# A change to a kernel

A Trainium2 kernel in raw Bass. Each change is traced through the code before it is run; then its result is given, and at the end why.

## The inputs

From the reference program:

~~~python
D_MODEL = 1024
BATCH = 1
SEQ = 2048
DEPTH = 2
N_A_LAYERS = DEPTH // 2
N_B_LAYERS = DEPTH - N_A_LAYERS
A_HEADS = 8
A_DK = 128
A_DV = 128
A_QK = A_HEADS * A_DK
A_V = A_HEADS * A_DV
A_CONV = 4
A_CONV_CH = 2 * A_QK + A_V
A_CHUNK = 64
A_IN = 2 * A_QK + 2 * A_V + 2 * A_HEADS
B_HEADS = 16
B_DH = 64
B_W = B_HEADS * B_DH
B_BLOCK = 128
B_IN = 2 * B_W
KV_IN = 2 * B_W + B_HEADS
NORM_EPS = 1e-6
kernel_name = "yoco_gdn_fox_sandwich_adaln"
_drawn_inputs = setup_inputs
def setup_inputs(seed: int = 0) -> dict:
    key = jax.random.key(seed)
    ks = iter(jax.random.split(key, 40))
    D = D_MODEL
    na, nb = N_A_LAYERS, N_B_LAYERS
    def nrm(shape, scale):
        return scale * jax.random.normal(next(ks), shape, jnp.float32)
    x = nrm((BATCH, SEQ, D), 1.0)
    c = nrm((BATCH, D), 1.0)
    a_mod_w = nrm((na, D, 3 * D), 0.5 * D ** -0.5)
    a_mod_b = nrm((na, 3 * D), 0.02)
    a_pre_g = 1.0 + nrm((na, D), 0.05)
    a_post_g = 1.0 + nrm((na, D), 0.05)
    a_w_in = nrm((na, D, A_IN), D ** -0.5)
    a_conv_w = nrm((na, A_CONV, A_CONV_CH), A_CONV ** -0.5)
    a_a_log = jnp.log(jax.random.uniform(next(ks), (na, A_HEADS), jnp.float32, 1.0, 16.0))
    dt = jnp.exp(jax.random.uniform(next(ks), (na, A_HEADS), jnp.float32, math.log(1e-3), math.log(0.1)))
    a_dt_bias = dt + jnp.log(-jnp.expm1(-dt))
    a_o_gain = 1.0 + nrm((na, A_DV), 0.05)
    a_w_out = nrm((na, A_V, D), A_V ** -0.5)
    kv_mod_w = nrm((D, 2 * D), 0.5 * D ** -0.5)
    kv_mod_b = nrm((2 * D,), 0.02)
    kv_norm_g = 1.0 + nrm((D,), 0.05)
    kv_w = jnp.concatenate([nrm((D, 2 * B_W), D ** -0.5), nrm((D, B_HEADS), 0.1 * D ** -0.5)], axis=1)
    kv_b_f = jax.random.uniform(next(ks), (B_HEADS,), jnp.float32, 1.0, 6.0)
    b_mod_w = nrm((nb, D, 3 * D), 0.5 * D ** -0.5)
    b_mod_b = nrm((nb, 3 * D), 0.02)
    b_pre_g = 1.0 + nrm((nb, D), 0.05)
    b_post_g = 1.0 + nrm((nb, D), 0.05)
    b_w_in = nrm((nb, D, B_IN), D ** -0.5)
    b_w_out = nrm((nb, B_W, D), B_W ** -0.5)
    return {"x": x, "c": c,
            "a_mod_w": a_mod_w, "a_mod_b": a_mod_b, "a_pre_g": a_pre_g, "a_post_g": a_post_g,
            "a_w_in": a_w_in, "a_conv_w": a_conv_w, "a_a_log": a_a_log, "a_dt_bias": a_dt_bias,
            "a_o_gain": a_o_gain, "a_w_out": a_w_out,
            "kv_mod_w": kv_mod_w, "kv_mod_b": kv_mod_b, "kv_norm_g": kv_norm_g, "kv_w": kv_w,
            "kv_b_f": kv_b_f,
            "b_mod_w": b_mod_w, "b_mod_b": b_mod_b, "b_pre_g": b_pre_g, "b_post_g": b_post_g,
            "b_w_in": b_w_in, "b_w_out": b_w_out}
def setup_inputs(seed=0):
    import zlib
    import numpy as np
    out = dict(_drawn_inputs(seed))
    spreads = {}
    factors = {'a_post_g': 3.306,
     'a_o_gain': 3.317,
     'kv_mod_b': 3.79,
     'kv_norm_g': 4.288,
     'b_mod_b': 2.873,
     'b_pre_g': 3.5,
     'b_post_g': 3.694}
    for name, (base, spread) in spreads.items():
        noise = np.random.default_rng([zlib.crc32(name.encode()), seed]).standard_normal(out[name].shape)
        drawn = base * np.exp(spread * noise) if base else spread * noise
        out[name] = __import__('jax').numpy.asarray(drawn.astype(out[name].dtype))
    for name, factor in factors.items():
        out[name] = (out[name] * factor).astype(out[name].dtype)
    return out
~~~

## The kernel

This version passes the check below. Parts that the changes do not touch are left out, as marked.

~~~python
import itertools
import math
from contextlib import ExitStack
import concourse.bass as bass
from concourse import mybir
F32 = mybir.dt.float32
F32R = mybir.dt.float32r
BF16 = mybir.dt.bfloat16
U8 = mybir.dt.uint8
ALU = mybir.AluOpType
ACT = mybir.ActivationFunctionType
AX = mybir.AxisListType
P = 128
# ... lines 14 to 16 left out
BLK = 512
NB = SEQ // BLK
NT = SEQ // P
AH = 8
# ... lines 21 to 23 left out
BIG = 1.0e30
class Stage:
# ... lines 26 to 34 left out
    def sb(self, name, shape, dt=F32):
        return self.ctx.enter_context(self.nc.sbuf_tensor(f"{self.name}_{name}", shape, dt))
    def ps(self, name, shape, dt=F32):
        return self.ctx.enter_context(self.nc.psum_tensor(f"{self.name}_{name}", shape, dt))
    def sem(self, name):
        self.sems.append(self.nc.alloc_semaphore(f"{self.name}_{name}"))
        return self.sems[-1]
    def pool_sem(self, name):
        return self.nc.alloc_semaphore(f"{self.name}_{name}")
    def block(self):
        return self.ctx.enter_context(self.nc.Block())
class Steps:
    def __init__(self, eng, sem):
        self.eng, self.sem, self.base, self.n = eng, sem, 0, 0
    def restart(self, base):
        self.base, self.n = base, 0
# ... lines 51 to 53 left out
    def wait(self):
        self.eng.wait_ge(self.sem, self.base + self.n)
def make_identity(pool, ident, sem):
    pool.memset(ident, 0.0).then_inc(sem, 1)
    pool.wait_ge(sem, 1)
    pool.affine_select(out=ident, in_=ident, compare_op=ALU.not_equal, fill=1.0, base=0,
                       pattern=[[-1, P]], channel_multiplier=1).then_inc(sem, 1)
class Modulated:
    def __init__(self, st, s_xnT, s_mod, gain, shift_at, scale_at, scratch):
        self.st, self.nc = st, st.nc
# ... lines 64 to 78 left out
    def load(self, sp, parts):
        for m in parts:
            n, k = m // KC, m % KC
            if m >= self.n_slots:
                sp.wait_ge(self.made, m - self.n_slots + 1)
            sp.dma_start(self.slots[m % self.n_slots], self.src[k * P:(k + 1) * P, n * BLK:(n + 1) * BLK])\
              .then_inc(self.x_in[m % self.n_slots], 16)
# ... lines 86 to 120 left out
class Mark:
    def __init__(self, st, name, per=1):
        self.sem, self.per = st.sem(name), per
    def done(self, ins):
        return ins.then_inc(self.sem, 1)
    def wait(self, eng, rnd, part=0):
        if rnd >= 0:
            eng.wait_ge(self.sem, rnd * self.per + part + 1)
HG = AH // 2
NC = SEQ // P
SB = 32
# ... lines 132 to 141 left out
def deltanet_projection(nc, x, c_cols, mods, s_mod, a_pre_g, a_w_in, a_conv_w, gate_cols, s_qkv, s_z, s_abT, s_G, s_cols, s_qh, s_PT, s_D,
                        s_X, s_B5, s_B6):
    QK, V = 2 * AH, AH
    QW, QS = D // 4, P // 4
    TILES = QK + 2 * V
    FIRST = QK + 2
# ... lines 148 to 150 left out
    def kind(T):
        return "qk" if T < QK else "v" if T < QK + V else "z"
    def step(T, n):
        return (T - FIRST) * NB + n
    with Stage(nc, "pa") as st:
# ... lines 156 to 187 left out
        bank_full, bank_free = Mark(st, "bank_full", NB), Mark(st, "bank_free", NB)
        convolved, silu_done, squared, summed, rooted, scaled = (Mark(st, n) for n in (
# ... lines 190 to 197 left out
        abs_ok, e_ok, eg_ok, qh_ok = Mark(st, "abs_ok"), Mark(st, "e_ok", 2), Mark(st, "eg_ok", 2), Mark(st, "qh_ok", 2)
        gram_ok, qkg_ok, b_ok, pt_ok, masked = (Mark(st, n, 2) for n in ("gram_ok", "qkg_ok", "b_ok", "pt_ok", "masked"))
        xt_ok, begun_half, begun = Mark(st, "xt_ok"), Mark(st, "begun_half"), Mark(st, "begun")
# ... lines 201 to 213 left out
        def mod_summed_at(T):
            return (T - 3) // 2 if T % 2 and 3 <= T < 3 + 2 * len(later) else None
# ... lines 216 to 218 left out
        def _(sp):
            def load_x(i):
                if i >= len(xs):
                    sp.wait_ge(turned_x, KC * (i // 4 - 1))
                sp.dma_start(xs[i % len(xs)], x[i * P:(i + 1) * P, :]).then_inc(x_in[i % len(xs)], 16)
# ... lines 224 to 230 left out
            for i in range(4):
                load_x(i)
# ... lines 233 to 238 left out
            for i in range(4, 8):
                load_x(i)
            sp.dma_start(wab, a_w_in[:, 4 * D:4 * D + 2 * AH].rearrange("(k p) f -> p k f", p=P)).then_inc(ab_in, 16)
            sp.dma_start(wraw[:, :, :], weights(0)).then_inc(w_first, 16)
            for i in range(8, NT):
                load_x(i)
# ... lines 245 to 290 left out
            sp.wait_ge(stored, 16 * QK)
# ... lines 292 to 299 left out
            for c in range(NC):
# ... lines 301 to 305 left out
                masked.wait(sp, c, 1)
# ... lines 307 to 322 left out
        def _(pool):
# ... lines 324 to 326 left out
            g.affine_select(out=ident[:, :], in_=ident[:, :], compare_op=ALU.not_equal, fill=1.0, base=0,
                            pattern=[[-1, P]], channel_multiplier=1).then_inc(ident_ok, 1)
# ... lines 329 to 336 left out
            def mask_products(c):
                for q in range(2):
                    pt_ok.wait(pool, c, q)
                    x = PT[:, group(q)]
                    masked.done(g.affine_select(out=x, in_=x, compare_op=ALU.is_ge, fill=0.0, base=0, pattern=[[0, HG], [1, P]],
                                                channel_multiplier=-1))
            def begin_batch(b):
                pool.wait_ge(bd_in, 16 * (b + 1))
                xt_ok.wait(pool, b - 1)
                begun_half.done(g.affine_select(out=X[:, :, :], in_=Bd[:, :, :], compare_op=ALU.is_gt, fill=0.0, base=0,
                                                pattern=[[1, SB], [-1, SB]], channel_multiplier=0))
                begun_half.wait(pool, b)
                begun.done(g.affine_select(out=X[:, :, :], in_=X[:, :, :], compare_op=ALU.not_equal, fill=1.0, base=0,
                                           pattern=[[1, SB], [-1, SB]], channel_multiplier=0))
# ... lines 351 to 371 left out
            for T in range(QK):
# ... lines 373 to 376 left out
            for T in range(QK, TILES + 1):
                for n in range(NB):
                    if n == 0 and T > QK and kind(T - 1) == "z":
                        bank_free.wait(pool, T - 1, NB - 1)
                        pool.dma_start(s_z[:, :, T - 1 - QK - V].rearrange("c p j -> p c j"), chunk_major(ybuf[:, 3:])).then_inc(late_stored, 16)
                    if n == 2 and T > QK and kind(T - 1) == "v":
# ... lines 383 to 391 left out
            pool.wait_ge(late_stored, 16 * (TILES - QK))
        @block.tensor
        def _(pe):
# ... lines 395 to 441 left out
            pe.wait_ge(consts_set, 1)
            pe.wait_ge(ab_split, 1)
            pe.wait_ge(w_split, 1)
            for n in range(NB):
                pe.wait_ge(h_made, (n + 1) * KC)
                passes(n, 1).then_inc(ab_full, 1)
                pe.wait_ge(ab_free, n + 1)
                bank_full.done(passes(n, 0))
                if n < 2:
                    for m in range((n + 2) * KC, (n + 3) * KC):
                        turn(m)
            for T in range(TILES):
                if T:
                    pe.wait_ge(w_split, T + 1)
                for n in range(NB):
                    if T:
                        bank_free.wait(pe, T - 1, n)
                        bank_full.done(passes(n, T % 2))
                    if n == 1 and mod_summed_at(T) is not None:
                        pe.wait_ge(mod_step, KC * (mod_summed_at(T) + 1))
                        rooted.wait(pe, T - 2)
# ... lines 463 to 471 stand in the diff
                        summed.done(ins)
                    if T == QK + 1 and n == 0:
                        pe.wait_ge(gates_dve, 13)
                        rooted.wait(pe, QK - 1)
                        for m, x in enumerate((negg, nbeta, beta, nbeg, ekg, egl)):
                            ins = nc.tensor.transpose(norm[:, m // 4, (m % 4) * P:(m % 4 + 1) * P], x, ident[:, :])
                        ins.then_inc(turned, 1)
                    q = step(T, n)
                    if q == 0:
                        pe.wait_ge(nn_ok, 3)
                    if q >= 0 and q % 3 == 0 and q // 3 < NC:
                        gram(q // 3)
        @block.vector
        def _(dve):
            v = nc.vector
            steps = Steps(dve, dve_step)
            v.memset(ones[:, :], 1.0).then_inc(consts_set, 1)
            v.memset(w_high[:, 1].bitcast(F32), 0.0)
            v.memset(w_low[:, 1].bitcast(F32), 0.0)
            v.memset(eps[:, :], EPS)
            v.memset(lnscale[:, :], math.log(SCALE))
# ... lines 493 to 503 left out
            def convolve(T):
# ... lines 505 to 509 left out
                if T > QK:
                    dve.wait_ge(late_stored, 16 * (T - QK))
# ... lines 512 to 623 left out
            for T in range(TILES + 1):
                for n in range(NB):
                    q = step(T, n)
                    if n == NB - 1 and T < TILES:
                        bank_full.wait(dve, T, n)
                        split_next(T)
                        if 1 <= T <= QK:
# ... lines 631 to 634 left out
                        if T == QK - 2:
                            gates_first()
                            gates_second()
                    if T == QK + 1 and n == 1:
# ... lines 639 to 645 left out
        def _(act):
# ... lines 647 to 661 left out
            def decays(c):
                s = c % 2
                act.wait_ge(gb_in[s], 16 * (c // 2 + 1))
                if c == 0:
                    act.wait_ge(nn_ok, 1)
                    act.wait_ge(stored, 16 * QK)
# ... lines 668 to 708 left out
            keep_ab(0)
            root_x(3)
            modulate(2)
            keep_ab(1)
            modulate(3)
            keep_ab(2)
            keep_ab(3)
            for T in range(TILES):
                for n in range(NB):
                    bank_full.wait(act, T, n)
                    if n == 0:
                        if kind(T) != "z" or T == QK + V:
                            convolved.wait(act, T - 1)
                        else:
                            act.wait_ge(late_stored, 16 * (T - QK))
                    bank_free.done(a.activation(ybuf[:, 3 + n * BLK:3 + (n + 1) * BLK], y[:, n], ACT.Silu if kind(T) == "z" else ACT.Copy))
                    if n == 1 and mod_summed_at(T) is not None:
                        p = mod_summed_at(T)
                        act.wait_ge(mod_summed, p + 1)
                        if p:
                            act.wait_ge(mod_stored, 16 * p)
                        a.activation(mrow, norm[0:1, 0:2].rearrange("p a b -> p (a b)"), ACT.Copy).then_inc(mod_copied, 1)
# ... lines 731 to 737 stand in the diff
                        rooted.done(a.activation(sq[:, :], sq[:, :], ACT.Exp, scale=-0.5))
                    q = step(T, n)
                    if q >= -2 and (q + 2) % 3 == 0 and (q + 2) // 3 < NC:
                        decays((q + 2) // 3)
                if kind(T) != "z":
                    convolved.wait(act, T)
                    if T < QK:
                        if T:
                            act.wait_ge(stored, 16 * T)
                        silu_done.done(a.activation(sil[:, :], acc[:, :], ACT.Silu))
                        silu_done.wait(act, T)
                        scaled.wait(act, T - 1)
                        squared.done(a.activation(sq[:, :], sil[:, :], ACT.Square))
                    else:
                        silu_done.done(a.activation(acc[:, :], acc[:, :], ACT.Silu))
                if T == QK - 2:
                    gates_first()
class Event:
    def __init__(self, st, name, per=2, credit=0):
        self.sem, self.per, self.credit = st.sem(name), per, credit
    def wait(self, eng, rnd, part, back=0):
        value = rnd * self.per + (part + 1 + self.credit - back * self.per)
        assert not isinstance(value, int) or value > 0
        eng.wait_ge(self.sem, value)
    def done(self, ins):
        return ins.then_inc(self.sem, 1)
    def give_credit(self, eng):
        if self.credit:
            eng.sem_inc(self.sem, self.credit)
def delta_rule(nc, s_qkv, s_z, s_cols, s_qh, s_PT, s_X, s_B5, s_B6, o_gain, s_uT):
    C = P
    with Stage(nc, "dr") as st:
# ... lines 770 to 779 left out
        R, VN, S, sq, rt, U = (st.sb(n, [P, AH, C]) for n in ("R", "VN", "S", "sq", "rt", "U"))
# ... lines 781 to 784 left out
        mark = lambda name, per=1: Mark(st, name, per)
# ... lines 786 to 796 left out
        def _(sp):
# ... lines 798 to 847 left out
        def _(pool):
# ... lines 849 to 852 left out
            g.affine_select(out=ident[:, :], in_=ident[:, :], compare_op=ALU.not_equal, fill=1.0, base=0,
                            pattern=[[-1, P]], channel_multiplier=1).then_inc(pool_set, 1)
            pool.wait_ge(dve_set, 3)
            def spread(to, of, mask, n):
                return g.tensor_tensor(to.rearrange("p q (b j) -> p q b j", b=n), of.unsqueeze(2).to_broadcast([P, of.shape[1], n, P // n]),
                                       mask.unsqueeze(1).to_broadcast([P, of.shape[1], n, P // n]), ALU.mult)
# ... lines 859 to 877 left out
        def _(pe):
# ... lines 879 to 954 left out
            def norms(c, f):
                for g in range(2):
                    sq_ok.wait(pe, c, g)
                    if g and f is not None:
# ... lines 959 to 965 left out
            for c in range(NC):
                f = c + 1 if c + 1 < NC else None
                state_products(c)
                if f is not None:
                    first_merge(f, c)
                solve(c)
                if f is not None:
                    second_merge(f, c)
                state_and_out(c)
                if f is not None:
# ... lines 976 to 978 left out
        def _(dve):
# ... lines 980 to 1063 left out
            for c in range(NC):
# ... lines 1065 to 1071 left out
                if f is not None:
# ... lines 1073 to 1077 left out
                if f is not None:
# ... lines 1079 to 1083 left out
        def _(act):
# ... lines 1085 to 1129 left out
            for c in range(NC):
                f = c + 1 if c + 1 < NC else None
                if f is not None:
# ... lines 1133 to 1135 left out
                if f is not None:
# ... lines 1137 to 1140 left out
                if f is not None:
# ... lines 1142 to 1144 left out
def output_projection(nc, name, s_uT, w_out, s_mod, gate_at, post_g, x, x_out, s_xnT):
    WS = 4
    with Stage(nc, name) as st:
# ... lines 1148 to 1150 left out
        gate, post = st.sb("gate", [P, D]), st.sb("post", [P, D])
        u = st.sb("u", [P, 2, KC, P])
        u_high, u_low = st.sb("u_high", [P, 2, KC, P], F32R), st.sb("u_low", [P, 2, KC, P], F32R)
        xt, xo, xn, xT = (st.sb(n, [P, 2, D]) for n in ("xt", "xo", "xn", "xT"))
        junk = st.sb("junk", [P, 2, D])
        ss = st.sb("ss", [P, 4, 1])
        y, turned = st.ps("y", [P, 2, D]), st.ps("turned", [P, 2, D])
        x_stored, t_stored = ([st.sem(f"{n}{s}") for s in range(2)] for n in ("x_stored", "t_stored"))
        w_in = [st.sem(f"w_in{s}") for s in range(WS)]
        u_in, x_in = ([st.pool_sem(f"{n}{s}") for s in range(2)] for n in ("u_in", "x_in"))
        rows_in = st.pool_sem("rows_in")
        ident_ok, step, act_step, w_split = (st.sem(n) for n in ("ident_ok", "step", "act_step", "w_split"))
        sp_passed, w_rounded = st.sem("sp_passed"), st.sem("w_rounded")
        ev = lambda n, per=1, credit=0: Event(st, n, per, credit)
        u_split, y_ok, r_ok, out_ok = ev("u_split"), ev("y_ok", credit=2), ev("r_ok"), ev("out_ok", credit=2)
        r2_ok, xn_ok, turned_ok, xT_ok = ev("r2_ok"), ev("xn_ok"), ev("turned_ok", credit=2), ev("xT_ok", credit=2)
        block = st.block()
        def loop(eng, first, body):
            with eng.Fori(0, NT // 2 - 1) as i:
                for s in range(2):
                    body(i * 2 + s, i, s, False)
            for c in range(NT - 2, NT):
# ... lines 1173 to 1196 stand in the diff
                if k >= WS:
                    sp.wait_ge(w_split, k - WS + 1)
                sp.dma_start(wraw[:, k % WS], w_out[k * P:(k + 1) * P, :]).then_inc(w_in[k % WS], 16)
            for s in range(2):
                sp.sem_inc(x_stored[s], 16)
                sp.sem_inc(t_stored[s], 16)
            def store(c, i, s, last):
                out_ok.wait(sp, c, 0)
                sp.sem_inc(sp_passed, 1)
                sp.dma_start(x_out[bass.ds(c * P, P), :], xo[:, s]).then_inc(x_stored[s], 16)
                if s_xnT is not None:
                    xT_ok.wait(sp, c, 0)
                    sp.sem_inc(sp_passed, 1)
                    sp.dma_start(s_xnT.rearrange("(k p) t -> p k t", p=P)[:, :, bass.ds(c * P, P)],
                                 xT[:, s].rearrange("p (k t) -> p k t", k=KC)).then_inc(t_stored[s], 16)
            loop(sp, 0, store)
            for s in range(2):
                sp.wait_ge(x_stored[s], 16 * (NT // 2 + 1))
                if s_xnT is not None:
                    sp.wait_ge(t_stored[s], 16 * (NT // 2 + 1))
        def project(pe, c, s, first=False):
            u_split.wait(pe, c, 0)
            out_ok.wait(pe, c, 0, back=2)
            for k in range(KC):
                if first:
                    pe.wait_ge(w_split, k + 1)
                for w, x in ((u_high, w_high), (u_high, w_low), (u_low, w_high)):
                    for half in range(2):
                        at = slice(half * BLK, (half + 1) * BLK)
                        ins = nc.tensor.matmul(y[:, s, at], w[:, s, k], x[:, k, at], start=k == 0 and w is u_high and x is w_high,
                                               stop=k == KC - 1 and w is u_low)
            y_ok.done(ins)
        @block.tensor
        def _(pe):
            project(pe, 0, 0, True)
            pe.wait_ge(ident_ok, 3)
            def body(c, i, s, last):
                if not (last and s == 1):
                    project(pe, c + 1, 1 - s)
                if s_xnT is not None:
# ... lines 1237 to 1240 left out
                    turned_ok.done(ins)
            loop(pe, 0, body)
        @block.vector
        def _(dve):
            v = nc.vector
            steps = Steps(dve, step)
            for e in (y_ok, out_ok, turned_ok, xT_ok):
                e.give_credit(dve)
            def split(c, i, s):
# ... lines 1250 to 1252 left out
                u_split.done(v.tensor_tensor(u_low[:, s], u[:, s], u_high[:, s].bitcast(F32), ALU.subtract))
# ... lines 1254 to 1263 left out
            def body(c, i, s, last):
# ... lines 1265 to 1272 left out
                if s_xnT is not None:
                    r2_ok.wait(dve, c, 0)
                    turned_ok.wait(dve, c, 0, back=2)
# ... lines 1276 to 1282 left out
                if s_xnT is not None:
                    turned_ok.wait(dve, c, 0)
# ... lines 1285 to 1290 left out
        def _(act):
# ... lines 1292 to 1298 left out
            per = 5 if s_xnT is not None else 2
# ... lines 1300 to 1305 left out
            def body(c, i, s, last):
                per = 2 if s_xnT is None else 4
# ... lines 1308 to 1311 left out
                if s_xnT is not None:
                    out_ok.wait(act, c, 0)
                    turned_ok.wait(act, c, 0, back=2)
                    root(xo[:, s], 2 + s, r2_ok, c)
            loop(act, 0, body)
def plain_projection(nc, name, s_xnT, s_mod, gain, shift_at, scale_at, w, first_scale, s_split, second, s_second,
# ... lines 1318 to 1323 left out
    with Stage(nc, name) as st:
# ... lines 1325 to 1335 left out
        bank_full, bank_free, turned_ok, copied = (st.sem(n) for n in ("bank_full", "bank_free", "turned_ok", "copied"))
# ... lines 1337 to 1344 left out
        def _(pool):
# ... lines 1346 to 1356 left out
        def _(sp):
# ... lines 1358 to 1361 left out
            h.load(sp, range(NB * KC))
# ... lines 1363 to 1398 left out
        def turn(pe, T):
# ... lines 1400 to 1405 left out
            ins.then_inc(turned_ok, 1)
        @block.tensor
        def _(pe):
# ... lines 1409 to 1426 left out
        def copy_turned(dve, T):
            i = T - HALF
            dve.wait_ge(turned_ok, i + 1)
# ... lines 1430 to 1433 left out
        def _(dve):
# ... lines 1435 to 1488 left out
        def _(act):
# ... lines 1490 to 1501 left out
            for T in range(HALF, TILES):
                i = T - HALF
                act.wait_ge(parts_ok, min(T, HALF + 1) + 1)
                if by_token and i >= 2:
                    act.wait_ge(turned_ok, i - 1)
# ... lines 1507 to 1514 left out
            if gates:
                act.wait_ge(turned_ok, HALF - 1)
                act.wait_ge(g_in, 32)
                evacuate(TILES, 0, ACT.Identity, 1.0, BH, bias=bias[:, :])
def attention(nc, s_K, s_Fp, s_V, s_Q, s_ZT, s_u2T):
    PAIRS = BH // 2
    NQ = BLK // P
    UNITS = [(p, qb) for p in range(PAIRS) for qb in (range(NB) if p == 0 else reversed(range(NB)))]
    START = [0]
    for _, qb in UNITS:
        START.append(START[-1] + 2 * (qb + 1))
    ROUNDS = START[-1]
    UNIT_OF = [u for u in range(len(UNITS)) for _ in range(START[u], START[u + 1])]
    ITEMS = [(u, h, sub, grp) for u, (_, qb) in enumerate(UNITS) for h in range(2) for sub in range(NQ) for grp in range(qb + 1)]
    FIRST = 2 * NQ
    ITEM_END = [2 * NQ * sum(qb + 1 for _, qb in UNITS[:u + 1]) for u in range(len(UNITS))]
    ROUGHS, DONE = [], FIRST
    for R in range(ROUNDS):
        due = [(ITEM_END[u] - DONE, max(START[u] - 4, 0)) for u in range(1, len(UNITS)) if ITEM_END[u] > DONE]
        take = max([-(-n // (d - R + 1)) for n, d in due if d >= R], default=0)
        ROUGHS.append(range(DONE, DONE + take))
        DONE += take
    TURN = {u: 1 + next(R for R in range(ROUNDS) if ITEM_END[u] - 1 in ROUGHS[R]) for u in range(1, len(UNITS))}
    ADDS = [1 if R == START[UNIT_OF[R]] and UNITS[UNIT_OF[R]][1] else 2 for R in range(ROUNDS)]
    ADDED = list(itertools.accumulate(ADDS))
    with Stage(nc, "at") as st:
        K1, Q1, K2, Q2 = ([st.sb(f"{n}{s}", [P, 2, SEQ], F32R) for s in range(2)] for n in ("K1", "Q1", "K2", "Q2"))
# ... lines 1542 to 1548 stand in the diff
        top = st.sb("top", [P, 2, 2 * NQ])
        minus_top = st.sb("minus_top", [2 * NQ, P], F32R)
        inv, u_buf = st.sb("inv", [P, 2, BLK]), st.sb("u", [P, 2, BLK])
        logits, rough = st.ps("logits", [P, 3, BLK]), st.ps("rough", [P, 3, BLK])
        o, total = st.ps("o", [P, BLK]), st.ps("total", [P, BLK])
        one_in, two_in = ([[st.sem(f"{n}{s}{b}") for b in range(NB)] for s in range(2)] for n in ("one_in", "two_in"))
        u_stored = [st.sem(f"u_stored{s}") for s in range(2)]
        top_in = st.sem("top_in")
        bits_set, masks_set, consts = st.sem("bits_set"), st.sem("masks_set"), st.sem("consts")
# ... lines 1558 to 1565 stand in the diff
            return [u for u in range(len(UNITS)) if START[u + 1] + lag == R]
        def turned_in(R):
            return [u for u in TURN if TURN[u] == R]
        def tiles(R):
# ... lines 1570 to 1575 stand in the diff
        def _(pool):
            g = nc.gpsimd
# ... lines 1578 to 1591 stand in the diff
            g.memset(ones[:, :], 1.0)
            g.memset(ident[:, :], 0.0).then_inc(bits_set, 1)
            pool.wait_ge(bits_set, 2)
            sel(ident, 1.0, ALU.not_equal, -1, 1).then_inc(consts, 1)
            pool.wait_ge(consts, 1)
# ... lines 1597 to 1602 stand in the diff
                xs, to = probs[:, R % 2, :, 1], sum_g[:, u % 2]
# ... lines 1604 to 1616 stand in the diff
                inv_ok.wait(pool, u)
                gated.wait(pool, u)
                u_ok.done(g.tensor_tensor(u_buf[:, u % 2], u_buf[:, u % 2], inv[:, u % 2], ALU.mult))
            for R in range(ROUNDS + 3):
# ... lines 1621 to 1626 stand in the diff
        def load_one(sp, p, n):
            for to, of in zip((K1, Q1), sources(p, n)):
                sp.dma_start(to[p % 2][0:DH, :, columns(n)].bitcast(F32), of[1]).then_inc(one_in[p % 2][n], 16)
        def load_gates(sp, p, n):
            sp.dma_start(K1[p % 2][DH:DH + 2, :, columns(n)].bitcast(F32), s_Fp[p * 2:p * 2 + 2, :, columns(n)].rearrange("h w t -> w h t"))\
              .then_inc(one_in[p % 2][n], 16)
        def load_two(sp, p, n):
            s, at, pair = p % 2, columns(n), slice(p * 2 * P, (p + 1) * 2 * P)
            queries = sources(p, n)[1]
            for to, of in ((K2[s][:, :, at].bitcast(F32), s_K[pair, at].rearrange("(h p) t -> p h t", p=P)),
                           (Q2[s][0:DH, :, at].bitcast(F32), queries[1]), (Q2[s][DH:P, :, at].bitcast(F32), queries[0]),
                           (V[s][:, n * NQ:(n + 1) * NQ], s_V[at, p * P:(p + 1) * P].rearrange("(k t) d -> t k d", t=P)),
                           (Z[s][:, at], s_ZT[p * P:(p + 1) * P, at])):
                sp.dma_start(to, of).then_inc(two_in[s][n], 16)
        @block.sync
        def _(sp):
            for n in range(NB):
                load_one(sp, 0, n)
                if n < 2:
                    sp.wait_ge(rows_k, n + 1)
                load_gates(sp, 0, n)
                if n:
# ... lines 1649 to 1657 left out
            for u, (p, qb) in enumerate(UNITS):
                fetch = [] if p + 2 >= PAIRS else [qb] if p else reversed(range(NB)) if qb == NB - 1 else []
# ... lines 1660 to 1664 left out
                sp.dma_start(s_u2T[p * P:(p + 1) * P, columns(qb)], u_buf[:, u % 2]).then_inc(u_stored[u % 2], 16)
            for s in range(2):
                sp.wait_ge(u_stored[s], 16 * (len(UNITS) // 2))
        @block.tensor
        def _(pe):
            def rough_logits(j):
                u, h, sub, grp = ITEMS[j]
                p, qb = UNITS[u]
                if j == 0 or ITEMS[j - 1][0] != u:
                    for n in range(qb + 1):
                        pe.wait_ge(one_in[p % 2][n], (p // 2 + 1) * ONE)
                width = BLK if grp < qb else (sub + 1) * P
                q_at = slice(qb * BLK + sub * P, qb * BLK + (sub + 1) * P)
                reduced.wait(pe, j - 3)
                bank = rough[:, j % 3]
                ins = nc.tensor.matmul(bank[:, 0:width], Q1[p % 2][0:DH + 2, h, q_at],
                                       K1[p % 2][0:DH + 2, h, grp * BLK:grp * BLK + width], start=True, stop=grp < qb)
                if grp == qb:
                    ins = nc.tensor.matmul(bank[:, sub * P:width], ident_b[:, :], mask_q[:, :], start=False, stop=True)
                rough_ok.done(ins)
            def exact_logits(R, t, kb, off, h):
                p, qb = UNITS[UNIT_OF[R]]
                l, s = 4 * R + 2 * t + h, p % 2
                q_at, k_at = slice(qb * BLK + off, (qb + 1) * BLK), slice(kb * P, (kb + 1) * P)
# ... lines 1689 to 1703 stand in the diff
                        ins = nc.tensor.matmul(o[at, off:BLK], V[p % 2][:, kb, at], probs[:, R % 2, t, h, off:BLK],
                                               start=kb == 0, stop=kb == NQ * (qb + 1) - 1)
                pv_ok.done(ins)
            def free_total(u, turned):
                logged.wait(pe, u)
                minus_ok.wait(pe, turned)
            def sum_tiles(u, turned):
                v_summed.wait(pe, ADDED[START[u + 1] - 1] - 1)
                g_summed.wait(pe, ADDED[START[u + 1] - 1] - 1)
                free_total(u - 1, turned)
                for h, x in enumerate((sum_v, sum_g)):
                    ins = nc.tensor.matmul(total[h * DH:(h + 1) * DH], ones[:, :], x[:, u % 2], start=True, stop=True)
                total_ok.done(ins)
            def turn_top(u, summed):
                top_ok.wait(pe, u)
                free_total(summed, u - 1)
                turned_ok.done(nc.tensor.transpose(total[0:2 * NQ, 0:P], top[:, u % 2], ident[:, :]))
            pe.wait_ge(masks_set, 1)
            pe.wait_ge(rows_q, 1)
            for j in range(FIRST):
                rough_logits(j)
# ... lines 1725 to 1727 left out
            for R in range(ROUNDS + 2):
                if R < ROUNDS:
                    u, items = UNIT_OF[R], ROUGHS[R]
                    p, qb = UNITS[u]
                    if R == START[u]:
                        for n in range(qb + 1):
# ... lines 1734 to 1736 left out
                    for t, kb, off in tiles(R):
                        for h in range(2):
                            exact_logits(R, t, kb, off, h)
# ... lines 1740 to 1748 left out
                    turn_top(turned, summed)
        @block.vector
        def _(dve):
            v = nc.vector
            v.memset(Q1[0][DH:DH + 3, :, 0:BLK].bitcast(F32), 1.0).then_inc(rows_q, 1)
            v.memset(Q1[0][DH:DH + 3, :, BLK:SEQ].bitcast(F32), 1.0).then_inc(rows_q, 1)
            def reduce(j):
                u, h, sub, grp = ITEMS[j]
                qb = UNITS[u][1]
                width = BLK if grp < qb else (sub + 1) * P
                if j == 0 or ITEMS[j - 1][0] != u:
                    top_ok.wait(dve, u - 2)
                rough_ok.wait(dve, j)
                reduced.done(v.tensor_reduce(partial[:, u % 2, h * NQ + sub, grp:grp + 1], rough[:, j % 3, 0:width], AX.X, ALU.max))
                if j == ITEM_END[u] - 1:
                    reduced.wait(dve, j)
                    turned_ok.wait(dve, u - 2)
                    top_ok.done(v.tensor_reduce(top[:, u % 2], partial[:, u % 2, :, 0:qb + 1], AX.X, ALU.max))
            def first_two(R):
                u = UNIT_OF[R]
                off = tiles(R)[1][2]
# ... lines 1770 to 1783 stand in the diff
            def gate(u):
                p, qb = UNITS[u]
                pv_ok.wait(dve, START[u + 1] - 1)
                dve.wait_ge(two_in[p % 2][qb], (p // 2 + 1) * TWO)
                if u >= 2:
                    dve.wait_ge(u_stored[u % 2], 16 * (u // 2))
                gated.done(v.tensor_tensor(u_buf[:, u % 2], o[:, :], Z[p % 2][:, columns(qb)], ALU.mult))
            for j in range(FIRST):
                reduce(j)
            for R in range(ROUNDS + 2):
                for u in ended(R, 1):
                    gate(u)
                if R < ROUNDS:
                    items, first = ROUGHS[R], R == START[UNIT_OF[R]]
                    half = 2 * -(-len(items) // 4)
                    for j in items[:half]:
                        reduce(j)
                    if not first:
                        add_up(R, 0)
                    for j in items[half:]:
                        reduce(j)
# ... lines 1805 to 1809 left out
        def _(act):
            a = nc.scalar
            act.preload_act_table_set("natural_log_exp_and_others")
            def place_top(u):
                p, qb = UNITS[u]
                if u:
                    act.wait_ge(top_in, 32 * u)
                turned_ok.wait(act, u)
                minus_ok.done(a.activation(minus_top[:, :], total[0:2 * NQ, 0:P], ACT.Copy, scale=-1.0))
                minus_ok.wait(act, u)
                for h in range(2):
                    act.dma_start(Q1[p % 2][DH + 2:DH + 3, h, columns(qb)].bitcast(F32), minus_top[h * NQ:(h + 1) * NQ].bitcast(F32))\
# ... lines 1822 to 1830 left out
            for R in range(ROUNDS + 2):
                if R < ROUNDS:
# ... lines 1833 to 1836 left out
                    for t, _, off in tiles(R):
                        for h in range(2):
                            l = 4 * R + 2 * t + h
                            logits_ok.wait(act, l)
                            probs_ok.done(a.activation(probs[:, R % 2, t, h, off:BLK], logits[:, l % 3, off:BLK], ACT.Exp))
# ... lines 1842 to 1898 left out
~~~

## The check

Each version is built for the chip and then run in the instruction-level simulator with its race detector on. The run must end, and the outputs must be finite and agree with the reference within bounds. A version can fail by a data race, a semaphore race, a deadlock, NaN or inf, wrong values, a read of memory that it has not written, or a refusal by the build. The simulator fills memory that was never written with NaN and refuses most reads of bytes that still belong to an earlier tile.

## Change 1, to the kernel above

~~~diff
--- before.py
+++ after.py
@@ -463,9 +463,9 @@
                         for m in range(2):
                             ins = nc.tensor.matmul(norm[0:1, m], ones[:, 0:1], macc[:, m * BLK:(m + 1) * BLK], start=True, stop=True)
                         ins.then_inc(mod_summed, 1)
-                    if n == NB - 1 and mod_summed_at(T) is not None:
+                    if n == 2 and mod_summed_at(T) is not None:
                         pe.wait_ge(mod_copied, mod_summed_at(T) + 1)
-                    if n == NB - 1 and 1 <= T <= QK:
+                    if n == 2 and 1 <= T <= QK:
                         squared.wait(pe, T - 1)
                         for m in range(NB):
                             ins = nc.tensor.matmul(norm[:, m], ones[:, :], sq[:, m * BLK:(m + 1) * BLK], start=True, stop=True)
@@ -731,7 +731,7 @@
                     if n == 0 and T % 2 == 0 and T + 2 < TILES:
                         act.wait_ge(w_split, T + 2)
                         act.dma_start(wraw[:, :, :], weights(T // 2 + 1)).then_inc(w_in, 16)
-                    if n == NB - 1 and 1 <= T <= QK:
+                    if n == 2 and 1 <= T <= QK:
                         summed.wait(act, T - 1)
                         steps.did(a.activation(sq[:, :], norm[:, :].rearrange("p a b -> p (a b)"), ACT.Ln, bias=eps[:, :]))
                         steps.wait()
@@ -1173,24 +1173,19 @@
                 body(c, c // 2, c % 2, True)
         @block.gpsimd
         def _(pool):
-            def load_u(c, s):
+            def load(c, s):
                 pool.dma_start(u[:, s], s_uT.rearrange("(k p) t -> p k t", p=P)[:, :, bass.ds(c * P, P)]).then_inc(u_in[s], 16)
-            def load_x(c, s):
                 pool.dma_start(xt[:, s], x[bass.ds(c * P, P), :]).then_inc(x_in[s], 16)
             for s in range(2):
-                load_u(s, s)
-            for s in range(2):
-                load_x(s, s)
+                load(s, s)
             pool.dma_start(gate[:, :], s_mod[:, gate_at:gate_at + D].to_broadcast([P, D])).then_inc(rows_in, 16)
             pool.dma_start(post[:, :], post_g.to_broadcast([P, D])).then_inc(rows_in, 16)
             make_identity(pool, ident[:, :], ident_ok)
             nc.gpsimd.memset(eps[:, :], EPS).then_inc(ident_ok, 1)
             with pool.Fori(0, NT // 2 - 1) as i:
                 for s in range(2):
-                    u_split.wait(pool, i * 2 + s, 0)
-                    load_u(i * 2 + (s + 2), s)
                     out_ok.wait(pool, i * 2 + s, 0)
-                    load_x(i * 2 + (s + 2), s)
+                    load(i * 2 + (s + 2), s)
         @block.sync
         def _(sp):
             for k in range(KC):
@@ -1542,7 +1537,7 @@
         V = [st.sb(f"V{s}", [P, NT, P]) for s in range(2)]
         Z = [st.sb(f"Z{s}", [P, SEQ]) for s in range(2)]
         ident, ident_b, ones = st.sb("ident", [P, P]), st.sb("ident_b", [P, P], BF16), st.sb("ones", [P, DH])
-        mask_q, mask_k = st.sb("mask_q", [P, P], BF16), st.sb("mask_k", [P, P], BF16)
+        mask_q = st.sb("mask_q", [P, P], BF16)
         probs = st.sb("probs", [P, 2, 2, 2, BLK])
         sum_v, sum_g = st.sb("sum_v", [P, 2, BLK]), st.sb("sum_g", [P, 2, BLK])
         partial = st.sb("partial", [P, 2, 2 * NQ, NB])
@@ -1558,8 +1553,8 @@
         rows_k, rows_q, rows_next = st.sem("rows_k"), st.sem("rows_q"), st.sem("rows_next")
         logits_ok, probs_ok, pv_ok, v_summed, g_summed, total_ok, logged, inv_ok, gated, u_ok = (Mark(st, n) for n in (
             "logits_ok", "probs_ok", "pv_ok", "v_summed", "g_summed", "total_ok", "logged", "inv_ok", "gated", "u_ok"))
-        rough_ok, reduced, top_ok, turned_ok, minus_ok = (Mark(st, n) for n in (
-            "rough_ok", "reduced", "top_ok", "turned_ok", "minus_ok"))
+        masked, rough_ok, reduced, top_ok, turned_ok, minus_ok = (Mark(st, n) for n in (
+            "masked", "rough_ok", "reduced", "top_ok", "turned_ok", "minus_ok"))
         block = st.block()
         ONE, TWO = 3 * 16, 5 * 16
         def ended(R, lag):
@@ -1570,6 +1565,16 @@
             r = R - START[UNIT_OF[R]]
             qb = UNITS[UNIT_OF[R]][1]
             return [(t, 2 * r + t, max(0, 2 * r + t - qb * NQ) * P) for t in range(2)]
+        def diagonal(R):
+            u = UNIT_OF[R]
+            d = R - START[u] - 2 * UNITS[u][1]
+            return 2 * u + d if d >= 0 else None
+        def ready(eng, R, t, h):
+            d = diagonal(R)
+            if d is None:
+                probs_ok.wait(eng, 4 * R + 2 * t + h)
+            else:
+                masked.wait(eng, 4 * d + 2 * t + h)
         def columns(n):
             return slice(n * BLK, (n + 1) * BLK)
         @block.gpsimd
@@ -1578,14 +1583,12 @@
             g.memset(K1[0][DH:DH + 3, :, 0:BLK].bitcast(F32), 1.0).then_inc(rows_k, 1)
             pool.wait_ge(rows_k, 1)
             g.memset(ident_b[:, :], 0.0)
-            g.memset(mask_q[:, :], 0.0)
-            g.memset(mask_k[:, :], 0.0).then_inc(bits_set, 1)
+            g.memset(mask_q[:, :], 0.0).then_inc(bits_set, 1)
             sel = lambda x, fill, op, step, mult: g.affine_select(
                 out=x[:, :], in_=x[:, :], compare_op=op, fill=fill, base=0, pattern=[[step, P]], channel_multiplier=mult)
             pool.wait_ge(bits_set, 1)
             sel(ident_b, 1.0, ALU.not_equal, -1, 1)
-            sel(mask_q, -BIG, ALU.is_ge, -1, 1)
-            sel(mask_k, -BIG, ALU.is_ge, 1, -1).then_inc(masks_set, 1)
+            sel(mask_q, -BIG, ALU.is_ge, -1, 1).then_inc(masks_set, 1)
             pool.wait_ge(masks_set, 1)
             g.memset(K1[0][DH:DH + 3, :, BLK:SEQ].bitcast(F32), 1.0).then_inc(rows_k, 1)
             pool.wait_ge(rows_k, 2)
@@ -1597,6 +1600,13 @@
             for x in (K1, Q1):
                 g.memset(x[1][DH:DH + 3].bitcast(F32), 1.0).then_inc(rows_next, 1)
             pool.wait_ge(rows_next, 2)
+            def mask(R):
+                for t, _, off in tiles(R):
+                    for h in range(2):
+                        probs_ok.wait(pool, 4 * R + 2 * t + h)
+                        x = probs[:, R % 2, t, h, off:off + P]
+                        masked.done(g.affine_select(out=x, in_=x, compare_op=ALU.is_ge, fill=0.0, base=0, pattern=[[1, P]],
+                                                    channel_multiplier=-1))
             def add_up(R):
                 u, n = UNIT_OF[R], ADDED[R] - ADDS[R]
                 (_, _, off_a), (_, _, off_b) = tiles(R)
@@ -1604,13 +1614,13 @@
                 if R == START[u]:
                     total_ok.wait(pool, u - 2)
                     if off_b:
-                        probs_ok.wait(pool, 4 * R + 1)
+                        ready(pool, R, 0, 1)
                         g_summed.done(g.tensor_copy(to[:, 0:off_b], xs[:, 0, 0:off_b]))
-                    probs_ok.wait(pool, 4 * R + 3)
+                    ready(pool, R, 1, 1)
                     g_summed.done(g.tensor_tensor(to[:, off_b:BLK], xs[:, 0, off_b:BLK], xs[:, 1, off_b:BLK], ALU.add))
                 else:
                     for t, off in ((0, off_a), (1, off_b)):
-                        probs_ok.wait(pool, 4 * R + 2 * t + 1)
+                        ready(pool, R, t, 1)
                         g_summed.wait(pool, n + t - 1)
                         g_summed.done(g.tensor_tensor(to[:, off:BLK], to[:, off:BLK], xs[:, t, off:BLK], ALU.add))
             def normalize(u):
@@ -1621,6 +1631,8 @@
                 for u in ended(R, 2):
                     normalize(u)
                 if R < ROUNDS:
+                    if diagonal(R) is not None:
+                        mask(R)
                     add_up(R)
         def sources(p, n):
             return [x[p * 2 * P:(p + 1) * 2 * P, columns(n)].rearrange("(h w d) t -> w d h t", h=2, w=2) for x in (s_K, s_Q)]
@@ -1689,15 +1701,13 @@
                 probs_ok.wait(pe, l - 3)
                 out = logits[:, l % 3, off:BLK]
                 nc.tensor.matmul(out, K1[s][0:DH + 3, h, k_at], Q1[s][0:DH + 3, h, q_at], start=True, stop=False)
-                if kb >= qb * NQ:
-                    nc.tensor.matmul(logits[:, l % 3, off:off + P], ident_b[:, :], mask_k[:, :], start=False, stop=False)
                 logits_ok.done(nc.tensor.matmul(out, K2[s][:, h, k_at], Q2[s][:, h, q_at], start=False, stop=True))
             def sum_values(R):
                 u = UNIT_OF[R]
                 p, qb = UNITS[u]
                 if R == START[u]:
                     gated.wait(pe, u - 1)
-                probs_ok.wait(pe, 4 * R + 3)
+                ready(pe, R, 1, 1)
                 for t, kb, off in tiles(R):
                     for h in range(2):
                         at = slice(h * DH, (h + 1) * DH)
@@ -1770,14 +1780,14 @@
                 xs, to = probs[:, R % 2, :, 0], sum_v[:, u % 2]
                 total_ok.wait(dve, u - 2)
                 if off:
-                    probs_ok.wait(dve, 4 * R)
+                    ready(dve, R, 0, 0)
                     v_summed.done(v.tensor_copy(to[:, 0:off], xs[:, 0, 0:off]))
-                probs_ok.wait(dve, 4 * R + 2)
+                ready(dve, R, 1, 0)
                 v_summed.done(v.tensor_tensor(to[:, off:BLK], xs[:, 0, off:BLK], xs[:, 1, off:BLK], ALU.add))
             def add_up(R, t):
                 u, n = UNIT_OF[R], ADDED[R] - ADDS[R]
                 off = tiles(R)[t][2]
-                probs_ok.wait(dve, 4 * R + 2 * t)
+                ready(dve, R, t, 0)
                 v_summed.wait(dve, n + t - 1)
                 to = sum_v[:, u % 2, off:BLK]
                 v_summed.done(v.tensor_tensor(to, to, probs[:, R % 2, t, 0, off:BLK], ALU.add))
~~~

### Trace

1. The hunks in diff order.
 - `deltanet_projection`, PE: the `mod_copied` wait and the `norm` sums move from `n == NB - 1` (3) to `n == 2`.
 - ACT: the `summed` wait, Ln and `rooted` Exp move to `n == 2`.
 - `output_projection`, Pool: `load_u` and `load_x` merge. The refill of `u[:, s]` now waits on `out_ok`, not `u_split`.
 - `attention`: `mask_k` goes, and semaphore `masked` and the helpers `diagonal` and `ready` appear.
 - Pool gets `mask(R)`, an in-place `affine_select` on `probs`. The masking matmul into `logits` goes. PE, DVE and Pool readers of `probs` wait through `ready`.

2. Does the earlier `norm` sum close a cycle? PE at T, n=2 first issues `bank_full.done(passes(n, T % 2))`, then runs `squared.wait(pe, T - 1)`. ACT issues Square(T-1) at the end of its iteration T-1, after `convolved.wait(act, T)` with its own index T-1. ACT reaches its n=2 branch after `bank_full.wait(act, T, 2)`, already supplied, and then waits on `summed`.
 For T=1, PE waits for squared(0), sums, and then issues bank 3. For T=16 the order is the same. At T=17, `rooted.wait(pe, QK - 1)` finds rooted(15), made at T=16, n=2. The placement of the DVE `convolve` call is left out. A wait for bank_full(T,3) before convolve(T-1) would close a cycle, but no printed line shows that.

3. Is `norm` overwritten too early? At odd T with a modulation sum, PE writes `norm[0:1, m]` at n=1 after rooted(T-2), which ACT makes at T-1, n=2. ACT copies it at n=1 and increments `mod_copied`. PE at n=2 waits for p+1, then for squared. For T=3, p=0, the count is 1.
 In other rounds squared(T-1) follows rooted(T-2) on ACT, whose Ln completed through `steps.wait()`. The old contents have therefore been read. The new Ln overwrites `sq` only after `summed`, and Square(T) still waits `scaled.wait(act, T - 1)`.

4. Does `out_ok` protect `u`? Pool loads c+2 after out_ok(c). The credit of 2 makes the waited value c+3, with DVE giving the credit.
 out_ok(c) needs y(c), whose matmuls signal y_ok(c) only after `u_split.wait(pe, c, 0)`. Both DVE reads of `u[:, s]` precede that: `u_low` also reads `u_high`, and its increment is `u_split`. The DVE lines between y and out_ok are left out, but out_ok already guarded `y` for `project(..)` with back=2.
 For c=0, Pool fills slot 0 with tile 2. For the last Fori trip, i=6, s=1, it fills slot 1 with tile 15.

5. Could the later u load deadlock? Tiles 0 and 1 are preloaded. PE body(c) projects c+1, whose u was loaded after out_ok(c-1). The printed PE chain goes forward: project(2) in body(1) needs out_ok(0). DVE's split calls are left out. A split of c+2 before out_ok(c) would hang, but the PE shape `if not (last and s == 1)` needs only c+1. Each `u_in[s]` has one DMA in flight, because the next waits for the consumer of the previous one. That satisfies the Trainium skill's DMA page on semaphores.

6. Which rounds are diagonal? A unit has 2(qb+1) rounds, and d = R - START[u] - 2qb.
 - Unit 0, qb=0: R=0,1 give indices 0,1.
 - Unit 1, qb=1: START=2, R=4,5 give 2,3.
 - Unit 31, qb=0: its two rounds give 62,63.
 Each round makes four increments in order t,h, so `masked.wait(eng, 4 * d + 2 * t + h)` matches: the last value is 4·63+3+1 = 256, equal to all increments.
 Tiles in those rounds have kb ≥ 4qb, the same set as the removed `if kb >= qb * NQ`.

7. Is the mask the right triangle? `x` is `probs[.., off:off + P]`, with partition k and free index q. `pattern=[[1, P]]` and multiplier -1 keep q-k ≥ 0 and fill 0. The removed `mask_k` used step 1, multiplier -1 and the same comparison. Off goes 0,128,256,384, so off:off+128 stays within 512. The operand is fp32 SBUF, legal for GpSimd.

8. Does any reader see unmasked or racing bytes?
 - PE: `ready(pe, R, 1, 1)` waits the fourth mask, which follows probs_ok(4R+3) and all earlier masks.
 - DVE first_two at unit 0: ready(0,0) waits masked 1 and copies columns 0:128. ready(1,0) then waits masked 3, covering both h=0 tiles.
 - DVE add_up at R=4, t=1 waits masked 4·2+2+1=11.
 - Pool reads h=1 after its own `masked` wait, which covers the GPSIMD page's warning about consecutive Pool instructions.
 While DVE reads h=0, Pool masks h=1: disjoint bytes.

9. Is `probs[R % 2]` reused safely? ACT's waits before exps of R+2 are left out. Any completion by PE, DVE or Pool of round R follows the relevant masks, since those readers wait for `masked`. The slot's release therefore keeps its meaning.

10. Can Pool now block PE? Pool iteration R does normalize(u) with START[u+1]+2 = R, then mask(R). It needs gated(u), from DVE iteration START[u+1]+1, and inv_ok(u). Take unit 4 (qb=3, START=20): R=26,27 are diagonal and unit 3 is normalized at 22. Unit 6 (qb=1, START=34): R=36 normalizes unit 5 and then masks.
 PE's call of sum_values(36) must come after exact_logits(36), and total_ok(5) depends on sums of rounds below 34. The lags for totals and inverses are left out, but the loops end at ROUNDS+2, bounding them near START+1. DVE's add_up(R,0) needs only the first mask, made from the first exp. No printed cycle appears.

11. Does the removed masking leave the logits group valid? `start=True, stop=False`, then `start=False, stop=True` on the same `out`. `ident_b` and `mask_q` remain for the rough pass, with masks_set still 1 for PE.

12. Exp now runs on unmasked future keys. `top` is the maximum over allowed keys only, through `mask_q`. Can a future logit exceed it by 88.7, making inf? The gate terms raise it by about softplus(-b_f) per step, about 0.3 at b_f=1, so up to roughly 40 over 127 keys. The printed projection interface takes a scale and a gain, and gains of 3.5 and 4.288 give an estimated q·k spread of about 16.
 For query 0, with one allowed key, the typical excess in a low-bias head is about 50 to 58, spread about 17. Passing 88 is a few percent per such head, perhaps 10 to 20 percent in all. Later queries have larger tops. An inf would be filled with 0 before any reader, so outputs stay finite; only a check of intermediate values would object.

13. Weighing: ordering closes at each printed access. The riskiest new access is Pool's in-place write of `probs`, closed by `ready` and `masked.done`. The remaining doubts are an overflow in exp before the mask, and left-out call positions. The forecast is a pass, with inf on the way as the leading alternative.

Verdict before the run: it passes the check (chance of passing: 77 in 100).

### Result

The version produced NaN or inf.

~~~text
NonfiniteError: dt.float32@at_logits_set+1024:[[1536, 128], [1, 512]]_acted has 1 nonfinite elements, 0.00152587890625%
~~~

## Trying a fix

Step 12 found it: `at_logits` at offset 1024 is bank 2, width 512 means `off=0`, and 1/65536 is the percentage. One future-key logit overflows Exp before Pool masks it. ACT must bound its exponent on diagonal rounds; capping there keeps Pool's mask and adds no engine dependency per tile.

~~~diff
--- before.py
+++ after.py
@@ -1538,5 +1538,5 @@
         Z = [st.sb(f"Z{s}", [P, SEQ]) for s in range(2)]
         ident, ident_b, ones = st.sb("ident", [P, P]), st.sb("ident_b", [P, P], BF16), st.sb("ones", [P, DH])
-        mask_q = st.sb("mask_q", [P, P], BF16)
+        mask_q, cap = st.sb("mask_q", [P, P], BF16), st.sb("cap", [P, 1])
         probs = st.sb("probs", [P, 2, 2, 2, BLK])
         sum_v, sum_g = st.sb("sum_v", [P, 2, BLK]), st.sb("sum_g", [P, 2, BLK])
@@ -1554,6 +1554,6 @@
         logits_ok, probs_ok, pv_ok, v_summed, g_summed, total_ok, logged, inv_ok, gated, u_ok = (Mark(st, n) for n in (
             "logits_ok", "probs_ok", "pv_ok", "v_summed", "g_summed", "total_ok", "logged", "inv_ok", "gated", "u_ok"))
-        masked, rough_ok, reduced, top_ok, turned_ok, minus_ok = (Mark(st, n) for n in (
-            "masked", "rough_ok", "reduced", "top_ok", "turned_ok", "minus_ok"))
+        masked, capped, rough_ok, reduced, top_ok, turned_ok, minus_ok = (Mark(st, n) for n in (
+            "masked", "capped", "rough_ok", "reduced", "top_ok", "turned_ok", "minus_ok"))
         block = st.block()
         ONE, TWO = 3 * 16, 5 * 16
@@ -1584,4 +1584,5 @@
             pool.wait_ge(rows_k, 1)
             g.memset(ident_b[:, :], 0.0)
+            g.memset(cap[:, :], 32.0)
             g.memset(mask_q[:, :], 0.0).then_inc(bits_set, 1)
             sel = lambda x, fill, op, step, mult: g.affine_select(
@@ -1821,4 +1822,5 @@
             a = nc.scalar
             act.preload_act_table_set("natural_log_exp_and_others")
+            act.wait_ge(masks_set, 1)
             def place_top(u):
                 p, qb = UNITS[u]
@@ -1849,5 +1851,11 @@
                             l = 4 * R + 2 * t + h
                             logits_ok.wait(act, l)
-                            probs_ok.done(a.activation(probs[:, R % 2, t, h, off:BLK], logits[:, l % 3, off:BLK], ACT.Exp))
+                            to, d = probs[:, R % 2, t, h, off:BLK], diagonal(R)
+                            if d is None:
+                                probs_ok.done(a.activation(to, logits[:, l % 3, off:BLK], ACT.Exp))
+                            else:
+                                capped.done(a.activation(to, logits[:, l % 3, off:BLK], ACT.Relu, bias=cap[:, :], scale=-1.0))
+                                capped.wait(act, 4 * d + 2 * t + h)
+                                probs_ok.done(a.activation(to, to, ACT.Exp, bias=cap[:, :], scale=-1.0))
                 for u in ended(R, 1):
                     invert(u)
~~~

Relu(32-x), then Exp(32-result), equals exp(min(x,32)), about 8e13 at most. Allowed keys should lie near or below zero, so only masked ones are capped; the extra rounding is about 2e-6. `capped` orders the in-place read and reaches 256. Pool sets `cap` without waiting for ACT. The risks are table support for Relu, the semaphore total and a hidden ordering fault elsewhere in the change. Chance of passing: 82 in 100.

The patched version passed the check.

The run confirms that bounding the exponent lets the version pass; it was not run on a chip. The patch cures the fault and keeps Pool's mask, and it adds no wait between engines per tile. It adds one ACT instruction, and a wait of ACT on its own `capped`, for each head of each tile in a diagonal round. An allowed logit above 32 in those rounds would be capped too. The extra `masks_set` wait on ACT was not tested alone. No other printed Exp of `logits` needs the bound.

## Why change 1 failed

Rule (code and message): Exp of an fp32 argument above about 88.7 is inf, and the check rejects inf on the way, even where a later mask would remove it.

Before the change, the matmul of `ident_b` by `mask_k` added -1e30 to the future keys ahead of `logits_ok`, so Exp gave 0. The subtracted `top` is taken over allowed keys only and bounds no others.

On a chip, every printed reader waits for `masked`, so a true select would replace the inf with 0. How the select treats inf was not tested there; harm unclear.

The trace in hindsight. Step 12 reached the cause and mis-weighed it: "Passing 88 is a few percent per such head, perhaps 10 to 20 percent in all." That put a probability on query 0 with assumed spreads. It showed no working for the q·k spread of about 16, left out the token-dependent part of the gate logit, and waved later queries away with "Later queries have larger tops". Its own figures, a typical excess of 50 to 58 with a spread of 17, already left 88.7 within about two spreads.

"Only a check of intermediate values would object" treated as remote what the stated check does: NaN or inf fails a version. "Outputs stay finite" also assumed how the select handles inf.

Step 13 then forecast a pass, though no printed line bounded the excess. The values recounted in steps 4, 6, 8 and 10 hold: c+3, 256, 11, START 20 and 34. The patched version kept those orderings and passed, so the runs showed no second fault.

To carry over. When a causal mask moves from before an exponential to after it, check whether the subtracted maximum also covers the masked entries. If not, require a bound on their excess below about 88.7, from the input factors or from a cap in the code, not an estimate for one row.
